# A change to a kernel

A Trainium2 kernel in raw Bass. Each change is traced through the code before it is run; then its result is given, and at the end why.

## The inputs

From the reference program:

~~~python
D_MODEL = 1024
BATCH = 1
SEQ = 1024
DEPTH = 1
HEAD_DIM = 64
SSM_WIDTH = 3 * D_MODEL // 8
FFT_WIDTH = D_MODEL // 4
ATT_WIDTH = D_MODEL - SSM_WIDTH - FFT_WIDTH
SSM_GROUP = 16
SSM_GROUPS = SSM_WIDTH // SSM_GROUP
SSM_STATE = 64
FFT_HEADS = FFT_WIDTH // HEAD_DIM
N_Q_HEADS = ATT_WIDTH // HEAD_DIM
N_KV_HEADS = 2
GQA_GROUP = N_Q_HEADS // N_KV_HEADS
KV_WIDTH = N_KV_HEADS * HEAD_DIM
IN_WIDTH = SSM_WIDTH + FFT_WIDTH + ATT_WIDTH + 2 * KV_WIDTH
WINDOW = 128
BLOCK = 128
KV_SPAN = 3 * BLOCK
D_FF = ((8 * D_MODEL // 3 + 255) // 256) * 256
DT_MIN = 1e-3
DT_MAX = 1e-1
RMS_EPS = 1e-6
NEG_INF = -1e30
PLE_DIM = 256
A_Q_HEADS = 8
A_KV_HEADS = 2
A_GROUP = A_Q_HEADS // A_KV_HEADS
A_WINDOW = 128
B_HEADS = 8
B_PATTERNS = ((128, 1), (512, 4), (2048, 16))
N_HEADS_TOTAL = A_Q_HEADS + B_HEADS
A_Q = A_Q_HEADS * HEAD_DIM
A_KV = A_KV_HEADS * HEAD_DIM
B_W = B_HEADS * HEAD_DIM
D_IN = A_Q + 2 * A_KV + 3 * B_W
D_MIX = A_Q + B_W
D_FF_2 = 2816
NUM_BUCKETS = 32
def setup_inputs(seed=0):
    out = dict(first_inputs(seed))
    for name, value in second_inputs(seed + 1).items():
        if name != "x":
            out[name + "_2"] = value
    return out
def setup_inputs(seed=0):
    import zlib
    import numpy as np
    out = dict(_drawn_inputs(seed))
    spreads = {}
    factors = {'b_ada': 2.981,
     'lam_re': 64.0,
     'log_dt': 24.352,
     'conv_b': 8.0,
     'ffn1_post_g_2': 3.534,
     'sinks_2': 8.0,
     'ffn2_pre_g_2': 3.091,
     'ffn2_post_g_2': 4.49,
     'ple_pre_g_2': 23.616,
     'lam_im': 8.0,
     'b_re': 8.0,
     'b_im': 8.0,
     'c_re': 8.0,
     'c_im': 8.0,
     'ple_post_g_2': 3.883}
    for name, (base, spread) in spreads.items():
        noise = np.random.default_rng([zlib.crc32(name.encode()), seed]).standard_normal(out[name].shape)
        drawn = base * np.exp(spread * noise) if base else spread * noise
        out[name] = __import__('jax').numpy.asarray(drawn.astype(out[name].dtype))
    for name, factor in factors.items():
        out[name] = (out[name] * factor).astype(out[name].dtype)
    return out
~~~

## The kernel

This version passes the check below. Parts that the changes do not touch are left out, as marked.

~~~python
from contextlib import ExitStack
import concourse.bass as bass
from concourse import mybir
F32, F32R = mybir.dt.float32, mybir.dt.float32r
ACT, ALU, AX = mybir.ActivationFunctionType, mybir.AluOpType, mybir.AxisListType
P = 128
KB = 1024
SBUF0 = 16512
SEQ, D, HD = 1024, 1024, 64
KT = D // P
TT = SEQ // P
FF = 2816
FT = FF // P
SSM_W, G, GC, NST, GSUB = 384, 24, 16, 64, 4
CH = 8
# ... lines 16 to 18 left out
NBUF = 3
# ... lines 20 to 41 left out
class Chain:
    def __init__(self, e, sem, base=0, passed=None):
        self.e, self.sem, self.base, self.passed, self.n = e, sem, base, passed, 0
    def then(self, ins):
        ins.then_inc(self.sem, 1)
        self.n += 1
        if self.passed:
            wait_alone(self.e, self.sem, self.base + self.n, self.passed)
        else:
            self.e.wait_ge(self.sem, self.base + self.n)
# ... lines 52 to 59 left out
def build(nc, t, out, last=6):
    ctx = ExitStack()
    with ctx:
        def at(name, shape, dt, off):
            return nc.alloc_sbuf_tensor_at(name, shape, dt, offset=SBUF0 + int(off))
        sems = {}
        def S(name):
            if name not in sems:
                sems[name] = ctx.enter_context(nc.semaphore(name))
            return sems[name]
        def dram(name, shape):
            return nc.dram_tensor(name, shape, F32, kind="Internal").ap()
        R1, R2, R3 = 88 * KB, 152 * KB, 200 * KB
# ... lines 73 to 81 left out
        act1 = at("act1", [P, SEQ], F32, R3)
        ident = at("ident", [P, P], F32, R3 + 4096)
        vec = at("vec", [P, 384], F32, R3 + 4608)
        mod = at("mod", [P, 48], F32, R3 + 6144)
        gain1 = at("gain1", [P, 32], F32, R3 + 6336)
# ... lines 87 to 93 left out
        xn = at("xn", [P, TT, D], F32, 0)
# ... lines 95 to 107 left out
        PS = ctx.enter_context(nc.psum_tensor("PS", [P, 8, 512], F32))
        PSr = PS[:].rearrange("p b n -> p (b n)")
# ... lines 110 to 118 left out
        G_GLU = seg("glu", "glu", t["w_glu"][0].rearrange("(k p) n -> p k n", p=P), 1)
# ... lines 120 to 129 left out
        for _ in range(2):
# ... lines 131 to 142 left out
        def load_chunk(e, kind, ap, i, g, b):
            wait_alone(e, S("w_used"), g + 1 - NBUF, S("idc"))
            dst = w_view(b, "cols" if kind == "pair" else kind, "raw")
            for h in range(2):
                if kind == "cols":
                    to, src = dst[:, 4 * h:4 * h + 4, :], ap[:, 4 * h:4 * h + 4, ds(i * 256, 256)]
                elif kind == "pair":
                    to, src = dst[:, :, h * P:h * P + P], ap[:, :, ds(i * P + h * FF, P)]
                elif kind == "rows":
                    to, src = dst[:, h, :], ap[ds(i, 1), :, h, :].rearrange("o p n -> p (o n)")
                else:
                    to, src = (dst[:, 0:2, :], ap[:, 0:2, :]) if h == 0 else (dst[:, 2, :], ap[:, 2, :])
# ... lines 155 to 161 left out
        def stream_split(e, first, end):
            def body(i, j, turn, g0, n, both=True):
                b = (g0 + j) % NBUF
                if both:
                    wait_alone(e, S(f"w_loaded{b}"), turn * 32 + 32 * ((g0 + j) // NBUF + 1), S("idc"))
                    e.tensor_copy(w_hi[b][:, 0:n], w_raw[b][:, 0:n]).then_inc(S("w_hi"), 1)
                wait_alone(e, S("w_hi"), i + (g0 + 1), S("idc"))
                e.tensor_tensor(w_lo[b][:, 0:n], w_raw[b][:, 0:n], w_hi[b][:, 0:n].bitcast(F32), ALU.subtract)\
                 .then_inc(S("w_split"), 1)
            end = min(end, g_end)
            if first <= G_DFT < end:
                stream_split(e, first, G_DFT)
                repeat(e, min(end, G_GLU) - G_DFT, NBUF, lambda i, j, turn: body(i, j, turn, G_DFT, 2048, False))
                first = min(end, G_GLU)
            if first <= G_GLU < end:
                stream_split(e, first, G_GLU)
                body(0, 0, 0, G_GLU, 3 * SSM_W)
                first = G_GLU + 1
            if first < end:
                repeat(e, end - first, NBUF, lambda i, j, turn: body(i, j, turn, first, 2048))
        rows_of = vector_rows(t)
        VC, r0 = {}, 0
        for name, ap in rows_of:
# ... lines 185 to 206 stand in the diff
            n = 0
            for name, ap in rows_of:
                r, done = VC[name], 0
                while done < ap.shape[0]:
                    k = min(ap.shape[0] - done, P - (r + done) % P)
                    e.dma_start(vrow[(r + done) % P:(r + done) % P + k, (r + done) // P, :],
                                ap[done:done + k, :]).then_inc(S("vr_ld"), 16)
                    done += k
                    n += 1
# ... lines 216 to 242 stand in the diff
                e.dma_start(sx[1][:, h * NST:(h + 1) * NST], t["lam_im"][0].rearrange("d g p -> (d g) p"))\
                 .then_inc(S("sp_ld"), 16)
            e.dma_start(ldt[:, 0:1], t["log_dt"][0].rearrange("d (g o) -> (d g) o", o=1)).then_inc(S("sp_ld"), 16)
# ... lines 246 to 308 stand in the diff
            e.wait_ge(S("sp_dt"), 1)
            ts = lambda o, i, s0, s1, *ops: ch.then(e.tensor_scalar(o, i, s0, s1, *ops))
            tt = lambda o, a, b, op: ch.then(e.tensor_tensor(o, a, b, op))
# ... lines 312 to 374 left out
            for k in range(2, CH + 1):
                r1, i1, r, i = pw[:, PR + 1, :], pw[:, PI + 1, :], pw[:, PR + k - 1, :], pw[:, PI + k - 1, :]
                tt(U, r, r1, ALU.mult)
                tt(V, i, i1, ALU.mult)
                tt(pw[:, PR + k, :], U, V, ALU.subtract)
                tt(U, r, i1, ALU.mult)
# ... lines 381 to 418 stand in the diff
        def prep_act_end(e):
            e.wait_ge(S("gr"), 1)
            e.dma_start(grow.rearrange("a (r c) -> (a r) c", c=P), gr16[:]).then_inc(S("gr_st"), 16)
        POST = [(post_m, grow[0], None, False), (post_f, grow[1], None, False),
# ... lines 423 to 438 left out
        def post_load_act(e, p):
            b, g, bias, _ = POST[p]
            src = t["x"][0] if p == 0 else xs
# ... lines 442 to 448 left out
        def post_sq_act(e, p, T):
            b, _, bias, half = POST[p]
            if bias is None:
                wait_rows(e, p, T)
                src = ys(T)
            else:
                e.wait_ge(S("n_y"), (p // 4) * 8 + T + 1)
                src = b.y[:]
# ... lines 457 to 461 left out
        def post_dve(e, p, T):
            b, _, bias, _ = POST[p]
            e.wait_ge(S("x_ld"), 16 * n_loads(p))
            src = ys(T)
            if bias is not None:
                if bias == "gate":
                    e.wait_ge(S("gs"), T + 1)
                    wait_rows(e, p, T)
                    e.tensor_tensor(b.y[:], src, gs[:, T % 4, :], ALU.mult).then_inc(S("n_y"), 1)
                else:
                    wait_rows(e, p, T)
                    e.tensor_tensor(b.y[:], src, b.bias[:], ALU.add).then_inc(S("n_y"), 1)
                src = b.y[:]
# ... lines 475 to 480 left out
            e.tensor_tensor(b.x[:, T, :], b.x[:, T, :], b.tmp[:], ALU.add).then_inc(S("n_x"), 1)
# ... lines 482 to 484 left out
            e.dma_start(dst[T * P:(T + 1) * P, :], POST[p][0].x[:, T, :]).then_inc(S("x_st"), 16)
        def norm_rows(n):
# ... lines 487 to 493 stand in the diff
            e.activation(act1[:], norm_rows(n)[:, T, :], ACT.Square, accum_out=stat[:, 3, T:T + 1]).then_inc(S("m_sq"), 1)
            e.wait_ge(S("m_sq"), n * 8 + T + 1)
            e.activation(stat[:, 4, T:T + 1], stat[:, 3, T:T + 1], ACT.Sqrt, bias=epsc[:, 0:1], scale=1.0 / D)\
# ... lines 497 to 500 left out
        def norm_scale_act(e, n, T):
            e.wait_ge(S("m_r"), n * 8 + T + 1)
            e.activation(xn[:, T, :], norm_rows(n)[:, T, :], ACT.Copy, scale=stat[:, 5, T:T + 1]).then_inc(S("m_xn"), 1)
        def norm_scale_dve(e, n, T):
            if n == 0:
                e.wait_ge(S("m_sq"), T + 1)
            e.tensor_scalar(xn[:, T, :], norm_rows(n)[:, T, :], stat[:, 5, T:T + 1], None, ALU.mult).then_inc(S("m_xd"), 1)
        def norm0_rows_dve(e):
            for T in range(TT):
                norm_r_dve(e, 0, T)
            e.wait_ge(S("m_r"), TT)
            for T in range(1, TT, 2):
                norm_scale_dve(e, 0, T)
        def norm_pe(e, n):
            for hf in range(2):
# ... lines 516 to 519 left out
                for k in range(KT):
                    q = n * 16 + hf * KT + k
                    if hf or k >= 4:
                        e.wait_ge(S("ht_f"), q - 3)
                        if n > 1:
                            e.wait_ge(S("ht_lo"), q - 3)
                    for i in range(4):
                        mm = e.transpose(PS[:, k % 4, i * P:(i + 1) * P], xn[:, hf * 4 + i, k * P:(k + 1) * P], ident[:])
                    mm.then_inc(S("ht_t"), 1)
# ... lines 529 to 535 stand in the diff
                if n > 1:
                    if q == 0:
# ... lines 538 to 542 left out
                wait(e, S("ht_lo"), n * 16 + q - 1)
# ... lines 544 to 558 left out
                e.tensor_tensor(h_lo[o], fold[q % 2][:], h_hi[o].bitcast(F32), ALU.subtract).then_inc(S("ht_lo"), 1)
# ... lines 560 to 604 left out
        def split_a(e, p, grp, m, j0, act):
            s0 = DN_S[p] + grp * 11
            b = (s0 + j0) % 3
            src = aT[:].rearrange("p (m k) n -> p m k n", k=2)[:, ds(m, 1), :, grp * 512:(grp + 1) * 512]\
# ... lines 609 to 734 left out
        def up_dve(e, f):
            def chunk(i, j, turn):
# ... lines 737 to 739 left out
                if f:
                    e.wait_ge(S("f_act"), i + (2 * FT + 1 + FT * (f - 1)))
                    e.tensor_tensor(a, act1[:], val, ALU.mult).then_inc(S("f_out"), 1)
# ... lines 743 to 751 left out
                e.wait_ge(S("f_gelu"), i + 1)
                e.wait_ge(S("f_tap"), i * 4 + 4)
# ... lines 754 to 767 stand in the diff
        Z2 += [(7 + c, "v", 0, 256, 4 * h, 4, P + 256 * c) for c in range(2) for h in range(2)]
        ZS = [(Z1, G_Z1), (Z2, G_Z2)]
# ... lines 770 to 790 stand in the diff
                e.wait_ge(S("z_lo"), z_count(z, w + 1, "qkv") + (len(Z_TO_DRAM[0]) if z else 0))
        def z_all_freed(e, z):
            for w in range(len(ZS[z][0]) - 4, len(ZS[z][0])):
                z_freed(e, z, w)
# ... lines 795 to 801 stand in the diff
                e.wait_ge(S("w_split"), g + 1)
                if w >= 4:
# ... lines 804 to 810 stand in the diff
                                   k == 0, k == KT - 1)
# ... lines 812 to 818 stand in the diff
                mm.then_inc(S("w_used") if end else S("z_rdy"), 1)
        def z_wait(e, z, c, end, inner):
            if end:
                e.wait_ge(S("w_used"), ZS[z][1] + c + 1)
            else:
                e.wait_ge(S("z_rdy"), inner + 1)
        def z_bias(z, kind, to):
            return 0.0 if z == 0 or kind == "v" else vcol("b_in", to if to < 5 else to + 1)
        def z_store(e, q, kind, to, width, t0, nt):
            e.wait_ge(S("z_lo"), q + 1)
            for st, dq, dv in ((zh, qkd[0], vd[0]), (zl, qkd[1], vd[1])):
# ... lines 830 to 832 left out
                else:
                    e.dma_start(dq[to * P:(to + 1) * P, :], st[q % 2][:].bitcast(F32)).then_inc(S(f"z_st{q % 2}"), 16)
        def z_act(e, z):
            if z:
                e.dma_start(vbias[:, 0:P], t["b_in_2"][0, 640:768].partition_broadcast(P)).then_inc(S("vb_ld"), 16)
                e.dma_start(vbias[:, P:640], t["b_in_2"][0, 1792:2304].partition_broadcast(P)).then_inc(S("vb_ld"), 16)
# ... lines 839 to 851 stand in the diff
                else:
                    wait(e, S(f"z_st{q % 2}"), 32 * (q // 2))
                    e.activation(zh[q % 2][:], src, ACT.Identity, bias=z_bias(z, kind, to)).then_inc(S("z_hi"), 1)
                    if due:
                        z_store(e, *due)
                    due = (q, kind, to, width, t0, nt)
            z_store(e, *due)
        def z_dve(e, z):
# ... lines 860 to 868 stand in the diff
                    e.wait_ge(S("z_lo"), q)
                    e.tensor_tensor(zv[:].rearrange("p (t n) -> p t n", t=nt), src.rearrange("p (t n) -> p t n", t=nt),
                                    vbias[:, to:to + width].unsqueeze(1).to_broadcast([P, nt, width]), ALU.add)\
                     .then_inc(S("z_vs"), 1)
                    e.wait_ge(S("z_hi"), q + 1)
                    e.tensor_tensor(zl[q % 2][:], zv[:], hi, ALU.subtract).then_inc(S("z_lo"), 1)
# ... lines 875 to 882 left out
        bd = at("bd", [P, 2, 2, P], F32, 62 * KB)
# ... lines 884 to 889 stand in the diff
            e.wait_ge(S("ff_ld"), 32)
# ... lines 891 to 904 left out
            for kt in range(TT):
# ... lines 906 to 909 left out
                for a in range(2):
                    for c in range(2):
                        cs = slice(c * P, (c + 1) * P)
                        mm = three(e, [PS[:, 2 * a + h, :] for h in range(2)], (fp_hi[:, kt, a, cs], fp_lo[:, kt, a, cs]),
# ... lines 914 to 919 stand in the diff
            e.wait_ge(S("w_hi"), g)
            e.activation(w_hi[g % NBUF][:], w_raw[g % NBUF][:], ACT.Copy).then_inc(S("w_hi"), 1)
        def fft_act(e):
# ... lines 923 to 926 left out
            for a in range(2):
                for c in range(2):
                    for h in range(2):
                        r = slice(h * HD, (h + 1) * HD)
                        e.activation(bd[r, a, c, h * HD:(h + 1) * HD], PS[r, 0, (a * 2 + c) * HD:(a * 2 + c + 1) * HD],
                                     ACT.Copy, scale=1.0 / 256).then_inc(S("ff_bd"), 1)
            for T in range(TT):
# ... lines 934 to 936 left out
                e.activation(fp_hi[:, T, :, :].rearrange("p a n -> p (a n)"), PS[:, 4 + T % 4, :], ACT.Copy).then_inc(S("ff_hi"), 1)
# ... lines 938 to 940 left out
            e.activation(y_hi[:, 3:5, :].rearrange("p a n -> p (a n)"), PSr[:, 0:2 * SEQ], ACT.Copy).then_inc(S("ff_y"), 1)
        def fft_dve(e):
            e.memset(bd[:], 0.0).then_inc(S("ff_bd"), 1)
            for T in range(TT):
# ... lines 945 to 953 stand in the diff
        ug = at("ug", [P, GSUB, CH, GC], F32, 24 * KB)
# ... lines 955 to 974 left out
        st4 = lambda q, n, d, g0: stn[:].rearrange("p q (d g) -> p q d g", d=2)[:, q:q + n, d, ds(g0, GSUB)]
        def ssm_turns(e, body):
            body(0, 0, 0)
# ... lines 978 to 983 stand in the diff
                wait(e, S("ss_ut"), i)
                e.activation(ug[:].rearrange("p g t c -> p t g c"),
                             u_nat[:].rearrange("p t (g c) -> p t g c", c=GC)[:, :, ds(g0, GSUB), :], ACT.Copy)\
# ... lines 987 to 992 left out
                e.activation(uT[:].rearrange("p g n -> p (g n)"), PS[:, 0, :], ACT.Copy).then_inc(S("ss_uc"), 1)
# ... lines 994 to 1005 left out
            for m in range(3):
                for h in range(2):
                    q = m * 2 + h
                    e.wait_ge(S("ss_yt"), q + 1)
                    src = PS[:, q % 2, :].rearrange("p (t n) -> p n t", t=4)
# ... lines 1011 to 1024 left out
        def ssm_sp(e):
            def turn_(i, j, turn):
# ... lines 1027 to 1029 left out
                wait_alone(e, S("ss_y"), i, S("idc"))
                for s in range(CH):
                    e.dma_start(mm_[s * GC:(s + 1) * GC, :, :],
                                kpd.rearrange("g c n -> c g n")[:, :, (7 - s) * GC:(7 - s) * GC + P]).then_inc(S("km"), 16)
                wait_alone(e, S("km"), i * 128 + 128, S("idc"))
            ssm_turns(e, turn_)
        def ssm_g(e, ch, d, g0, tmp):
# ... lines 1037 to 1039 left out
            b1, b2 = (bb[k][:].rearrange("p (d g) c -> p d g c", d=2)[:, d, ds(g0, GSUB), :]
                      .unsqueeze(2).to_broadcast([P, GSUB, CH, GC]) for k in range(2))
            g4 = [gs_[:, k, d].rearrange("p g (t c) -> p g t c", c=GC) for k in range(2)]
            for k, (x0, x1, op) in enumerate((((r, b1), (m, b2), ALU.add), ((m, b1), (r, b2), ALU.subtract))):
                for y, (a, b) in enumerate((x0, x1)):
                    ch.then(e.tensor_tensor(tmp[y][:, :, 0:CH, :], a, b, ALU.mult))
                ch.then(e.tensor_tensor(g4[k], tmp[0][:, :, 0:CH, :], tmp[1][:, :, 0:CH, :], op))
        def ssm_pool(e):
            e.wait_ge(S("ff_y2"), 1)
            one = Chain(e, S("ss_rf"))
            one.then(e.tensor_copy(rf[:, 0, 0, :], stn[:, C8, :]))
            one.then(e.tensor_copy(rf[:, 1, 0, :], stn[:, S8, :]))
            for k in range(6):
                c, s = rf[:, 0, k, :], rf[:, 1, k, :]
# ... lines 1054 to 1058 left out
            def turn_(i, j, turn):
                g0 = i * GSUB
                ch = Chain(e, S("ssp"), i * NPL, S("idc"))
                wait_alone(e, S("ss_gp"), i * 2, S("idc"))
                ssm_g(e, ch, 0, g0, gt)
                wait_alone(e, S("ssd"), (i - 1) * ND + 1, S("idc"))
# ... lines 1065 to 1256 left out
        sk = at("sk", [P, 14], F32, R3 + 7328)
# ... lines 1258 to 1340 left out
        def att_pe(e, s, a):
# ... lines 1342 to 1346 left out
            def scores(m):
                d, b, k0, k1, _ = s.units[m]
# ... lines 1349 to 1405 left out
        def att_act(e, s, a):
            n, g_, p_ = s.h0 * TT, s.h0 * 2, s.h0
            def exps(m):
                _, _, k0, k1, _ = s.units[m]
# ... lines 1410 to 1413 left out
            def high(m):
                _, b, _, _, chunks = s.units[m]
                _, kb0, _ = s.group(m // 4)
# ... lines 1417 to 1453 left out
        def att_dve(e, s, a):
            n, g_ = s.h0 * TT, s.h0 * 2
            e.wait_ge(S("sk_ld"), 32)
            def score(m):
                d, b, k0, k1, _ = s.units[m]
# ... lines 1459 to 1468 left out
            def low_(m):
                _, b, _, _, chunks = s.units[m]
                _, kb0, _ = s.group(m // 4)
# ... lines 1472 to 1514 left out
        nsk = at("nsk", [P, 14], F32, R3 + 6720)
# ... lines 1516 to 1558 left out
        with nc.Block() as block:
            @block.sync
            def _(e):
# ... lines 1562 to 1571 left out
                stream_load(e, G_PLE[0] + NBUF, g_end)
                e.wait_ge(S("x_st"), 16 * TT * last)
# ... lines 1574 to 1580 stand in the diff
                stream_split(e, G_OUT1[0] + 2, G_OUT2[0] + 2)
                att_pool(e, att_ab, mem_ab)
                stream_split(e, G_OUT2[0] + 2, g_end)
            @block.tensor
            def _(e):
# ... lines 1586 to 1606 left out
                if last > 5:
                    norm_pe(e, 5)
# ... lines 1609 to 1626 stand in the diff
                out_act(e, 0)
                for f, p in ((0, 1), (1, 2)):
                    if last > p:
# ... lines 1630 to 1638 left out
                if last > 5:
                    ple_act(e)
            @block.vector
# ... lines 1642 to 1647 stand in the diff
                att_dve(e, att_bi, mem_bi)
                out_dve(e, 0)
# ... lines 1650 to 1704 left out
~~~

## The check

Each version is built for the chip and then run in the instruction-level simulator with its race detector on. The run must end, and the outputs must be finite and agree with the reference within bounds. A version can fail by a data race, a semaphore race, a deadlock, NaN or inf, wrong values, a read of memory that it has not written, or a refusal by the build. The simulator fills memory that was never written with NaN and refuses most reads of bytes that still belong to an earlier tile.

## Change 1, to the kernel above

~~~diff
--- before.py
+++ after.py
@@ -185,22 +185,24 @@
             VC[name] = r0
             r0 += ap.shape[0]
         NV = r0
-        vrow = at("vrow", [P, 3, P], F32, R1)
-        ada = [at(f"ada{b}", [P, 4, D], F32, 32 * KB + b * 16 * KB) for b in range(2)]
-        cz = at("cz", [P, KT, 6, 6], F32, R1 + 2 * KB)
-        mod6 = at("mod6", [6, D], F32, R1 + 4 * KB)
+        vrow = at("vrow", [P, 3, P], F32, 50 * KB)
+        ada = [at(f"ada{i}", [P, D], F32, R1 + i * 4 * KB) for i in range(16)]
+        acc = [at(f"acc{i}", [P, D], F32, 32 * KB + i * 4 * KB) for i in range(2)]
+        lw = [act1, at("lw1", [P, D], F32, 84 * KB)]
+        lacc = at("lacc", [P, D], F32, 28 * KB)
+        cst = at("cst", [P, 8], F32, R3 + 6784)
+        sgn, ones = cst[:, 0:2], cst[:, 2:3]
         NQ = 23
         WR, WI, RHO, C8, S8, PR, PI, PRD, PID = 0, 1, 2, 3, 4, 5, 14, 23, 32
-        pw = at("pw", [2 * G, NQ, P], F32, R1 + 28 * KB)
-        sx = [at(f"sx{i}", [2 * G, P], F32, R1 + 40 * KB + i * 512) for i in range(20)]
-        ldt = at("ldt", [2 * G, 2], F32, R1 + 51 * KB)
-        crow = [at(f"crow{i}", [P, 3, P], F32, R1 + 52 * KB + i * 1536) for i in range(2)]
-        braw = [at(f"braw{i}", [P, 2, G, GC], F32, R1 + 55 * KB + i * 3 * KB) for i in range(2)]
+        pw = at("pw", [2 * G, NQ, P], F32, 32 * KB)
+        sx = [at(f"sx{i}", [2 * G, P], F32, 64 * KB + i * 512) for i in range(15)]
+        ldt = at("ldt", [2 * G, 2], F32, 50 * KB + 1536)
+        crow = [at(f"crow{i}", [P, 3, P], F32, 60 * KB + i * 1536) for i in range(2)]
+        braw = [at(f"braw{i}", [P, 2, G, GC], F32, 44 * KB + i * 3 * KB) for i in range(2)]
         stn = at("stn", [P, 41, 2 * G], F32, 64 * KB)
         bb = [at(f"bb{i}", [P, 2 * G, GC], F32, 72 * KB + i * 3 * KB) for i in range(2)]
         cc = [at(f"cc{i}", [P, SSM_W], F32, 78 * KB + i * 1536) for i in range(2)]
-        sgn = at("sgn", [P, 2], F32, 81 * KB)
-        btmp = [at(f"btmp{i}", [P, 2 * G, GC], F32, R1 + 40 * KB + i * 3 * KB) for i in range(2)]
+        btmp = at("btmp", [P, 2 * G, GC], F32, 81 * KB)
         gcol = lambda i: gain1[:, i:i + 1]
         vcol = lambda name, i: vec[:, VC[name] + i:VC[name] + i + 1]
         def rows_dma(e):
@@ -216,27 +218,22 @@
             return n
         def prep_sp(e):
             n = rows_dma(e)
+            w = t["w_ada"][0].rearrange("(k p) n -> k p n", p=P)
+            for i in range(16):
+                v, k = (1, 0)[i // 8], i % 8
+                e.dma_start(ada[i][:], w[k, :, v * D:(v + 1) * D]).then_inc(S(f"ada_ld{i // 4}"), 16)
             stream_load(e, 0, NBUF)
-            w = t["w_ada"][0].rearrange("(h k p) n -> h p k n", p=P, h=2)
-            for c in range(12):
-                if c >= 2:
-                    e.wait_ge(S("ada_mm"), c - 1)
-                for k in range(4):
-                    e.dma_start(ada[c % 2][:, k, :], w[c % 2, :, k, (c // 2) * D:(c // 2 + 1) * D])\
-                     .then_inc(S(f"ada_ld{c % 2}"), 16)
-                if c == 1:
-                    e.dma_start(xn[:], t["x"][0].rearrange("(t p) n -> p t n", p=P)).then_inc(S("x0_ld"), 16)
             return n
         N_VR = sum(-(-(VC[n] % P + ap.shape[0]) // P) for n, ap in rows_of)
         def prep_pool(e):
             ch = Chain(e, S("idc"))
             ch.then(e.memset(ident[:], 0.0))
+            ch.then(e.memset(ones, 1.0))
             for r, v in ((slice(0, NST), 1.0), (slice(NST, P), -1.0)):
                 ch.then(e.memset(sgn[r, 0:1], v))
                 ch.then(e.memset(sgn[r, 1:2], -v))
             ch.then(e.affine_select(out=ident[:], in_=ident[:], compare_op=ALU.not_equal, fill=1.0, base=0,
                                     pattern=[[-1, P]], channel_multiplier=1))
-        def prep_act(e):
             for h in range(2):
                 e.dma_start(sx[0][:, h * NST:(h + 1) * NST], t["lam_re"][0].rearrange("d g p -> (d g) p"))\
                  .then_inc(S("sp_ld"), 16)
@@ -246,63 +243,104 @@
             cr, ci = (t[n][0].rearrange("g c p -> (g c) p").rearrange("(m r) p -> r m p", r=P) for n in ("c_re", "c_im"))
             for k, pair in enumerate(((cr, ci), (ci, cr))):
                 for h in range(2):
-                    e.dma_start(crow[k][:, :, h * NST:(h + 1) * NST], pair[h]).then_inc(S("sp_ld"), 16)
+                    e.dma_start(crow[k][:, :, h * NST:(h + 1) * NST], pair[h]).then_inc(S("c_ld"), 16)
             for k, pair in enumerate((("b_re", "b_im"), ("b_im", "b_re"))):
                 for h in range(2):
                     for d in range(2):
                         e.dma_start(braw[k][h * NST:(h + 1) * NST, d, :, :],
-                                    t[pair[h]][0, d].rearrange("g p c -> p g c")).then_inc(S("sp_ld"), 16)
+                                    t[pair[h]][0, d].rearrange("g p c -> p g c")).then_inc(S("b_ld"), 16)
+            e.dma_start(sk[:, 0:6], t["sink"][0].partition_broadcast(P)).then_inc(S("sk_ld"), 16)
+            e.dma_start(sk[:, 6:14], t["sinks_2"][0].partition_broadcast(P)).then_inc(S("sk_ld"), 16)
+        def late_load(e, i):
+            v, k = 2 + i // 8, i % 8
+            e.dma_start(lw[i % 2][:], t["w_ada"][0][k * P:(k + 1) * P, v * D:(v + 1) * D]).then_inc(S(f"lw_ld{i % 2}"), 16)
+        def late_pool(e, v):
+            if v == 2:
+                e.wait_ge(S("ht_lo"), 16)
+                late_load(e, 0)
+                late_load(e, 1)
+            else:
+                e.wait_ge(S("mod_mm"), v)
+            for k in range(KT):
+                i = (v - 2) * 8 + k
+                e.wait_ge(S(f"lw_ld{i % 2}"), 16 * (i // 2 + 1))
+                if k == 0:
+                    e.tensor_scalar(lacc[:], lw[i % 2][:], vcol("c", k), None, ALU.mult).then_inc(S("lacc"), 1)
+                else:
+                    e.scalar_tensor_tensor(lacc[:], lw[i % 2][:], vcol("c", k), lacc[:], ALU.mult, ALU.add)\
+                     .then_inc(S("lacc"), 1)
+                e.wait_ge(S("lacc"), i + 1)
+                if i + 2 < 32:
+                    late_load(e, i + 2)
+        def prep_act(e):
+            for i in range(4):
+                e.dma_start(xn[:, 2 * i:2 * i + 2, :], t["x"][0].rearrange("(t p) n -> p t n", p=P)[:, 2 * i:2 * i + 2, :])\
+                 .then_inc(S(f"x0_ld{i}"), 16)
+        def prep_exp_act(e):
             e.wait_ge(S("sp_ld"), 16 * N_SP)
             e.activation(ldt[:, 1:2], ldt[:, 0:1], ACT.Exp).then_inc(S("sp_dt"), 1)
-        N_SP = 5 + 4 + 8
+        N_SP = 5
+        def mod_pe(e, src, out):
+            for n in range(KT):
+                mm = e.matmul(out[:, n:n + 1], src[:, n * P:(n + 1) * P], ones, start=True, stop=True)
+            mm.then_inc(S("mod_mm"), 1)
         def prep_pe(e):
             e.wait_ge(S("vr_ld"), 16 * N_VR)
-            e.wait_ge(S("idc"), 6)
+            e.wait_ge(S("idc"), 7)
             for m in range(3):
                 k = min(P, NV - m * P)
-                mm = e.transpose(PS[:, 0, m * P:m * P + k], vrow[0:k, m, :], ident[0:k, 0:k])
+                mm = e.transpose(PS[:, 6, m * P:m * P + k], vrow[0:k, m, :], ident[0:k, 0:k])
             mm.then_inc(S("vc_t"), 1)
-            for c in range(12):
-                e.wait_ge(S("cz"), 7)
-                e.wait_ge(S(f"ada_ld{c % 2}"), 64 * (c // 2 + 1))
-                for k in range(4):
-                    for h in range(2):
-                        mm = e.matmul(PS[0:6, 6 + h, :], cz[:, (c % 2) * 4 + k, c // 2, :], ada[c % 2][:, k, h * 512:(h + 1) * 512],
-                                      start=c == 0 and k == 0, stop=c == 11 and k == 3)
-                mm.then_inc(S("ada_mm"), 1)
-                if c == 3:
-                    e.wait_ge(S("sp_ld"), 16 * N_SP)
-                    for i in range(2):
-                        for m in range(3):
-                            mm = e.transpose(PS[:, 4 + i, m * P:(m + 1) * P], crow[i][:, m, :], ident[:])
-                    mm.then_inc(S("c_t"), 1)
-            e.wait_ge(S("pw"), 1)
-            e.wait_ge(S("cc"), 2)
-            for q in range(NQ):
-                mm = e.transpose(PS[:, 2 + q // 10, (q % 10) * 48:(q % 10) * 48 + 48], pw[:, q, :], ident[0:48, 0:48])
-            mm.then_inc(S("pw_t"), 1)
-            e.wait_ge(S("md6"), 1)
+            e.wait_ge(S("c_ld"), 64)
+            for i in range(2):
+                for m in range(3):
+                    mm = e.transpose(PS[:, 4 + i, m * P:(m + 1) * P], crow[i][:, m, :], ident[:])
+            mm.then_inc(S("c_t"), 1)
+            for i in range(2):
+                e.wait_ge(S("ada_c"), 8 * i + 8)
+                mod_pe(e, acc[i], PS[:, 7, i * 8:i * 8 + 8])
+        def gates_pe(e):
+            e.wait_ge(S("gain"), 4)
+            e.transpose(PS[0:16, 5, 0:P], gain1[:, 16:32], ident[:]).then_inc(S("gr_t"), 1)
+        def ada_dve(e, i):
             for k in range(KT):
-                mm = e.transpose(PS[:, 1, k * 6:(k + 1) * 6], mod6[:, k * P:(k + 1) * P], ident[0:6, 0:6])
-            mm.then_inc(S("md_t"), 1)
-            e.wait_ge(S("mod"), 5)
-            e.transpose(PS[0:16, 5, 0:P], gain1[:, 16:32], ident[:]).then_inc(S("gr_t"), 1)
+                if k % 4 == 0:
+                    e.wait_ge(S(f"ada_ld{i * 2 + k // 4}"), 64)
+                if k == 0:
+                    e.tensor_scalar(acc[i][:], ada[i * 8][:], vcol("c", 0), None, ALU.mult).then_inc(S("ada_c"), 1)
+                else:
+                    e.wait_ge(S("ada_c"), 8 * i + k)
+                    e.scalar_tensor_tensor(acc[i][:], ada[i * 8 + k][:], vcol("c", k), acc[i][:], ALU.mult, ALU.add)\
+                     .then_inc(S("ada_c"), 1)
+        def mod_dve(e, n, v, src):
+            e.wait_ge(S("mod_mm"), n)
+            e.tensor_tensor(mod[:, v * 8:v * 8 + 8], src, vec[:, VC["b_ada"] + v * 8:VC["b_ada"] + v * 8 + 8], ALU.add)\
+             .then_inc(S("mod_v"), 1)
+        def gain_pre_dve(e, i, v, g):
+            e.scalar_tensor_tensor(gain1[:, i * 8:i * 8 + 8], mod[:, v * 8:v * 8 + 8], 1.0,
+                                   vec[:, VC[g]:VC[g] + 8], ALU.add, ALU.mult).then_inc(S("gain"), 1)
         def prep_dve(e):
             for i in range(2):
                 e.memset(junk[:, i:i + 1], 0.0).then_inc(S("f_out"), 1)
-            e.wait_ge(S("sk_ld"), 32)
-            e.tensor_scalar(nsk[:], sk[:], -1.0, None, ALU.mult).then_inc(S("nsk"), 1)
             e.wait_ge(S("f_out"), 2)
             e.memset(epsc[:, 0:1], EPS).then_inc(S("eps"), 1)
             e.memset(epsc[:, 1:2], 4 * EPS).then_inc(S("eps"), 1)
             e.wait_ge(S("vc_t"), 1)
-            e.tensor_copy(vec[:, 0:NV], PS[:, 0, 0:NV]).then_inc(S("vc"), 1)
-            e.wait_ge(S("idc"), 6)
-            e.memset(cz[:], 0.0).then_inc(S("cz"), 1)
-            e.wait_ge(S("cz"), 1)
+            e.tensor_copy(vec[:, 0:NV], PS[:, 6, 0:NV]).then_inc(S("vc"), 1)
             e.wait_ge(S("vc"), 1)
-            for v in range(6):
-                e.tensor_copy(cz[:, :, v, v], vec[:, VC["c"]:VC["c"] + KT]).then_inc(S("cz"), 1)
+            ada_dve(e, 0)
+            norm0_rows_dve(e)
+            e.wait_ge(S("c_t"), 1)
+            e.tensor_scalar(cc[0][:], PS[:, 4, 0:SSM_W], sgn[:, 0:1], None, ALU.mult).then_inc(S("cc"), 1)
+            e.tensor_scalar(cc[1][:], PS[:, 5, 0:SSM_W], -1.0, None, ALU.mult).then_inc(S("cc"), 1)
+            ada_dve(e, 1)
+            for i, v in ((0, 1), (1, 0)):
+                mod_dve(e, i + 1, v, PS[:, 7, i * 8:i * 8 + 8])
+            e.wait_ge(S("mod_v"), 2)
+            gain_pre_dve(e, 0, 1, "g_pre_mix")
+        def chain_dve(e):
+            e.wait_ge(S("sk_ld"), 32)
+            e.tensor_scalar(nsk[:], sk[:], -1.0, None, ALU.mult).then_inc(S("nsk"), 1)
             ch = Chain(e, S("spd"))
             lre, lim = sx[0][:], sx[1][:]
             X, TH, Q, Y, A, B, W2, T0, T1, M = (sx[i][:] for i in range(2, 12))
@@ -381,38 +419,37 @@
                 tt(V, i, r1, ALU.mult)
                 tt(pw[:, PI + k, :], U, V, ALU.add)
             e.memset(junk[:, 0:1], 0.0).then_inc(S("pw"), 1)
-            e.wait_ge(S("c_t"), 1)
-            e.tensor_scalar(cc[0][:], PS[:, 4, 0:SSM_W], sgn[:, 0:1], None, ALU.mult).then_inc(S("cc"), 1)
-            e.tensor_scalar(cc[1][:], PS[:, 5, 0:SSM_W], -1.0, None, ALU.mult).then_inc(S("cc"), 1)
+        def pw_dve(e, half, src):
+            e.wait_ge(S("pw_t"), half + 1)
+            for b in range(2) if half == 0 else range(1):
+                q = 20 * half + 10 * b
+                k = min(10, NQ - q)
+                e.tensor_copy(stn[:, q:q + k, :], src[:, 512 * b:512 * b + 48 * k].rearrange("p (q n) -> p q n", n=48))\
+                 .then_inc(S("pw_ev"), 1)
+        def tables_dve(e):
+            ch = Chain(e, S("spb"))
+            tt = lambda o, a, b, op: ch.then(e.tensor_tensor(o, a, b, op))
+            e.wait_ge(S("pw_ev"), 3)
+            e.wait_ge(S("b_ld"), 128)
             ch.then(e.tensor_scalar(braw[1][:], braw[1][:], sgn[:, 1:2], None, ALU.mult))
-            e.wait_ge(S("pw_t"), 1)
-            for b in range(3):
-                k = min(10, NQ - 10 * b)
-                ch.then(e.tensor_copy(stn[:, 10 * b:10 * b + k, :], PS[:, 2 + b, 0:48 * k].rearrange("p (q n) -> p q n", n=48)))
             for k in range(CH + 1):
                 ch.then(e.tensor_copy(stn[:, PRD + k, :], stn[:, PR + CH - k, :]))
                 ch.then(e.tensor_copy(stn[:, PID + k, :], stn[:, PI + CH - k, :]))
             wr, wi = (stn[:, q, :].unsqueeze(2).to_broadcast([P, 2 * G, GC]) for q in (WR, WI))
             b1, b2 = (braw[i][:].rearrange("p d g c -> p (d g) c") for i in range(2))
-            tt(btmp[0][:], b1, wr, ALU.mult)
-            tt(btmp[1][:], b2, wi, ALU.mult)
-            tt(bb[0][:], btmp[0][:], btmp[1][:], ALU.add)
-            tt(btmp[0][:], b2, wr, ALU.mult)
-            tt(btmp[1][:], b1, wi, ALU.mult)
-            tt(bb[1][:], btmp[0][:], btmp[1][:], ALU.subtract)
-            norm0_rows_dve(e)
-            e.wait_ge(S("ada_mm"), 12)
-            e.tensor_copy(mod6[:], PSr[0:6, 3072:4096]).then_inc(S("md6"), 1)
-            e.wait_ge(S("md_t"), 1)
-            e.tensor_tensor(mod[:].rearrange("p (v k) -> p k v", v=6), PS[:, 1, 0:48].rearrange("p (k v) -> p k v", v=6),
-                            vec[:, VC["b_ada"]:VC["b_ada"] + 48].rearrange("p (v k) -> p k v", v=6), ALU.add).then_inc(S("mod"), 1)
-            e.wait_ge(S("mod"), 1)
-            for i, (v, g) in enumerate(((1, "g_pre_mix"), (4, "g_pre_ffn"))):
-                e.scalar_tensor_tensor(gain1[:, i * 8:i * 8 + 8], mod[:, v * 8:v * 8 + 8], 1.0,
-                                       vec[:, VC[g]:VC[g] + 8], ALU.add, ALU.mult).then_inc(S("mod"), 1)
+            tt(bb[0][:], b1, wr, ALU.mult)
+            tt(btmp[:], b2, wi, ALU.mult)
+            tt(bb[0][:], bb[0][:], btmp[:], ALU.add)
+            tt(bb[1][:], b2, wr, ALU.mult)
+            tt(btmp[:], b1, wi, ALU.mult)
+            tt(bb[1][:], bb[1][:], btmp[:], ALU.subtract)
+        def gates_dve(e):
+            mod_dve(e, 6, 5, PS[:, 4, 0:8])
+            e.wait_ge(S("mod_v"), 6)
+            gain_pre_dve(e, 1, 4, "g_pre_ffn")
             for i, (v, g) in enumerate(((2, "g_post_mix"), (5, "g_post_ffn"))):
                 e.tensor_tensor(gain1[:, 16 + i * 8:24 + i * 8], mod[:, v * 8:v * 8 + 8], vec[:, VC[g]:VC[g] + 8],
-                                ALU.mult).then_inc(S("mod"), 1)
+                                ALU.mult).then_inc(S("gain"), 1)
             e.wait_ge(S("gr_t"), 1)
             e.tensor_copy(gr16[:], PS[0:16, 5, 0:P]).then_inc(S("gr"), 1)
         gr16 = at("gr16", [16, P], F32, R3 + 6816)
@@ -487,7 +524,7 @@
             return xn if n == 0 else POST[n - 1][0].x
         def norm_sq_act(e, n, T):
             if n == 0:
-                e.wait_ge(S("x0_ld"), 16)
+                e.wait_ge(S(f"x0_ld{T // 2}"), 16)
                 e.wait_ge(S("eps"), 2)
             else:
                 e.wait_ge(S("n_x"), (n - 1) * 8 + T + 1)
@@ -529,7 +566,7 @@
         def norm_out_act(e, n):
             g, s = NORM[n]
             if n == 0:
-                e.wait_ge(S("mod"), 5)
+                e.wait_ge(S("gain"), 1)
             for q in range(16):
                 k = q % KT
                 e.wait_ge(S("ht_t"), n * 16 + q + 1)
@@ -754,14 +791,17 @@
                 e.tensor_tensor(a, act1[:], a, ALU.mult).then_inc(S("f_out"), 1)
             repeat(e, FT, 6, chunk)
         u_nat = at("u_nat", [P, CH, SSM_W], F32, 32 * KB)
-        fT = at("fT", [P, 2, SEQ], F32, 44 * KB)
+        fT = at("fT", [P, 2, SEQ], F32, 52 * KB)
         zh = [at(f"zh{i}", [P, SEQ], F32R, i * 4 * KB) for i in range(2)]
         zl = [at(f"zl{i}", [P, SEQ], F32R, 8 * KB + i * 4 * KB) for i in range(2)]
         zv = at("zv", [P, SEQ], F32, 16 * KB)
         vbias = at("vbias", [P, 640], F32, 60 * KB)
-        Z1 = [(0, "u", 0, 256, 0, 4, 0), (0, "u", 0, 256, 4, 4, 0), (1, "u", 0, P, 0, 8, 256), (1, "f", P, P, 0, 0, 0),
-              (2, "f", 0, P, 0, 0, 1), (2, "q", P, P, 0, 0, 0), (3, "q", 0, P, 0, 0, 1), (3, "q", P, P, 0, 0, 2),
-              (4, "k", 0, P, 0, 0, 3), (4, "v", P, P, 0, 8, 0)]
+        Z1 = [(0, "u", 0, P, 0, 0, 0), (0, "u", P, P, 0, 0, 1), (1, "u", 0, P, 0, 0, 2), (1, "f", P, P, 0, 0, 0),
+              (2, "f", 0, P, 0, 0, 1), (2, "q", P, P, 0, 0, 0), (3, "q", 0, P, 0, 0, 1), (3, "m", 0, P, 0, 0, 2),
+              (3, "q", P, P, 0, 0, 2), (4, "p", 0, P, 0, 0, 0), (4, "k", 0, P, 0, 0, 3), (4, "m", 0, P, 0, 0, 3),
+              (4, "p", 0, P, 0, 0, 1), (4, "t", 0, P, 0, 8, 0), (4, "t", 0, P, 0, 8, 1), (4, "v", P, P, 0, 8, 0),
+              (4, "t", 0, P, 0, 8, 2), (4, "m", 0, P, 0, 0, 4)]
+        u_tr = at("u_tr", [P, 3, SEQ], F32, 16 * KB)
         Z2 = [(0, "q", 0, P, 0, 0, 0), (0, "q", P, P, 0, 0, 1), (1, "q", 0, P, 0, 0, 2), (1, "q", P, P, 0, 0, 3),
               (2, "k", 0, P, 0, 0, 4), (2, "v", P, P, 0, 8, 0)]
         Z2 += [(3 + r // 2, "q" if r < 4 else "k", r % 2 * P, P, 0, 0, 5 + r) for r in range(8)]
@@ -770,21 +810,25 @@
         Z_TO_DRAM = [[w for w, s in enumerate(slots) if s[1] in "qkv"] for slots, _ in ZS]
         def z_slots(z):
             slots, _ = ZS[z]
-            inner, kept = 0, 0
-            if z:
-                inner = sum(1 for w, s in enumerate(Z1) if not (w + 1 == len(Z1) or Z1[w + 1][0] != s[0]))
-                kept = len(Z_TO_DRAM[0])
+            own = [[w for w, s in enumerate(slots_) if s[1] not in "mp"] for slots_, _ in ZS]
+            last = lambda k, w: max(x for x in own[k] if ZS[k][0][x][0] == ZS[k][0][w][0]) == w
+            inner = sum(not last(k, w) for k in range(z) for w in own[k])
+            kept = sum(len(Z_TO_DRAM[k]) for k in range(z))
             for w, s in enumerate(slots):
-                end = w + 1 == len(slots) or slots[w + 1][0] != s[0]
+                end = s[1] not in "mp" and last(z, w)
                 yield w, s, end, inner, kept
-                inner += not end
+                inner += s[1] not in "mp" and not end
                 kept += s[1] in "qkv"
         def z_count(z, w, kinds):
             return sum(1 for k, s in enumerate(ZS[z][0]) if k < w and s[1] in kinds)
         def z_freed(e, z, w):
             kind = ZS[z][0][w][1]
-            if kind in "uf":
-                e.wait_ge(S("z_uf"), z_count(z, w + 1, "uf"))
+            if kind in "uft":
+                e.wait_ge(S("z_uf"), z_count(z, w + 1, "uft"))
+            elif kind == "m":
+                e.wait_ge(S("mod_v"), 2 + z_count(z, w + 1, "m"))
+            elif kind == "p":
+                e.wait_ge(S("pw_ev"), z_count(z, w + 1, "p") + 1)
             elif z and kind == "v":
                 e.wait_ge(S("z_vs"), z_count(z, w + 1, "v"))
             else:
@@ -795,7 +839,7 @@
         def z_pe(e, z):
             slots, g0 = ZS[z]
             e.wait_ge(S("ht_lo"), 16 * (1 if z == 0 else 4))
-            for w, (c, kind, c0, width, t0, nt, _), end, _, _ in z_slots(z):
+            for w, (c, kind, c0, width, t0, nt, to), end, _, _ in z_slots(z):
                 g = g0 + c
                 b = g % NBUF
                 o = w % 4 * SEQ
@@ -804,7 +848,22 @@
                     z_freed(e, z, w - 4)
                 wh, wl = w_view(b, "cols", "hi"), w_view(b, "cols", "lo")
                 cs = slice(c0, c0 + width)
-                if nt == 0:
+                if kind == "t":
+                    e.wait_ge(S("z_uf"), to + 1)
+                    for T in range(CH):
+                        mm = e.transpose(PSr[:, o + T * P:o + (T + 1) * P], u_tr[:, to, T::CH], ident[:])
+                elif kind == "m":
+                    e.wait_ge(S("lacc"), 8 * (to - 1))
+                    mod_pe(e, lacc, PSr[:, o:o + 8])
+                    continue
+                elif kind == "p":
+                    e.wait_ge(S("pw"), 1)
+                    for i in range(20 if to == 0 else NQ - 20):
+                        mm = e.transpose(PSr[:, o + i // 10 * 512 + i % 10 * 48:o + i // 10 * 512 + i % 10 * 48 + 48],
+                                         pw[:, 20 * to + i, :], ident[0:48, 0:48])
+                    mm.then_inc(S("pw_t"), 1)
+                    continue
+                elif nt == 0:
                     for k in range(KT):
                         mm = three(e, [PSr[:, o + h * 512:o + h * 512 + 512] for h in range(2)], (wh[:, k, cs], wl[:, k, cs]),
                                    [(h_hi[:, k, h * 512:(h + 1) * 512], h_lo[:, k, h * 512:(h + 1) * 512]) for h in range(2)],
@@ -812,7 +871,7 @@
                 else:
                     for i in range(nt):
                         T = t0 + i
-                        pos = slice(T, SEQ, CH) if kind == "u" else slice(T * P, (T + 1) * P)
+                        pos = slice(T * P, (T + 1) * P)
                         for k in range(KT):
                             mm = three(e, [PSr[:, o + i * width:o + (i + 1) * width]], (h_hi[:, k, pos], h_lo[:, k, pos]),
                                        [(wh[:, k, cs], wl[:, k, cs])], k == 0, k == KT - 1)
@@ -839,13 +898,17 @@
             due = None
             for w, (c, kind, c0, width, t0, nt, to), end, inner, q in z_slots(z):
                 src = PSr[:, w % 4 * SEQ:(w % 4 + 1) * SEQ]
+                if kind in "mp":
+                    continue
                 if z and kind == "v":
                     e.wait_ge(S("z_vs"), z_count(z, w + 1, "v"))
                     src = zv[:]
                 else:
                     z_wait(e, z, c, end, inner)
                 if kind == "u":
-                    e.activation(u_nat[:, t0:t0 + nt, to:to + width], src.rearrange("p (t n) -> p t n", t=nt), ACT.Copy)\
+                    e.activation(u_tr[:, to, :], src, ACT.Copy).then_inc(S("z_uf"), 1)
+                elif kind == "t":
+                    e.activation(u_nat[:, :, to * P:(to + 1) * P], src.rearrange("p (t n) -> p t n", t=nt), ACT.Copy)\
                      .then_inc(S("z_uf"), 1)
                 elif kind == "f":
                     e.activation(fT[:, to, :], src, ACT.Copy).then_inc(S("z_uf"), 1)
@@ -860,9 +923,13 @@
             if z:
                 e.wait_ge(S("vb_ld"), 32)
             for w, (c, kind, c0, width, t0, nt, to), end, inner, q in z_slots(z):
+                src = PSr[:, w % 4 * SEQ:(w % 4 + 1) * SEQ]
+                if kind == "m":
+                    mod_dve(e, to + 1, to, src[:, 0:8])
+                if kind == "p":
+                    pw_dve(e, to, src)
                 if kind not in "qkv":
                     continue
-                src = PSr[:, w % 4 * SEQ:(w % 4 + 1) * SEQ]
                 hi = zh[q % 2][:].bitcast(F32)
                 if z and kind == "v":
                     z_wait(e, z, c, end, inner)
@@ -884,6 +951,7 @@
         fp_hi = at("fp_hi", [P, TT, 2, 2 * P], F32R, R1 + 16 * KB)
         fp_lo = at("fp_lo", [P, TT, 2, 2 * P], F32R, R1 + 48 * KB)
         def fft_loads(e):
+            e.wait_ge(S("c_t"), 1)
             e.dma_start(cd[:], t["dft_head"]).then_inc(S("ff_ld"), 16)
             e.dma_start(wf[:], t["w_fft"][0].rearrange("(a h) d e -> (h d) a e", h=2)).then_inc(S("ff_ld"), 16)
         def fft_pe(e):
@@ -914,6 +982,9 @@
                                    [(wh[:, c, h * 512:(h + 1) * 512], wl[:, c, h * 512:(h + 1) * 512]) for h in range(2)],
                                    kt == 0 and c == 0, kt == TT - 1 and c == 1)
                 mm.then_inc(S("w_used"), 1)
+            e.wait_ge(S("lacc"), 32)
+            mod_pe(e, lacc, PS[:, 4, 0:8])
+            gates_pe(e)
         def dft_high(e, kt):
             g = G_DFT + kt
             e.wait_ge(S(f"w_loaded{g % NBUF}"), 32 * (g // NBUF + 1))
@@ -945,9 +1016,11 @@
                 e.wait_ge(S("ff_hi"), T + 1)
                 e.tensor_tensor(fp_lo[:, T, :, :].rearrange("p a n -> p (a n)"), PS[:, 4 + T % 4, :],
                                 fp_hi[:, T, :, :].rearrange("p a n -> p (a n)").bitcast(F32), ALU.subtract).then_inc(S("ff_lo"), 1)
+            tables_dve(e)
             e.wait_ge(S("ff_y"), 1)
             e.tensor_tensor(y_lo[:, 3:5, :].rearrange("p a n -> p (a n)"), PSr[:, 0:2 * SEQ],
                             y_hi[:, 3:5, :].rearrange("p a n -> p (a n)").bitcast(F32), ALU.subtract).then_inc(S("ff_y2"), 1)
+            gates_dve(e)
         q1 = GSUB * P
         y_nat = at("y_nat", [P, CH, SSM_W], F32, 0)
         yT = at("yT", [P, 3, SEQ], F32, 12 * KB)
@@ -978,6 +1051,7 @@
             body(1, 1, 0)
             repeat(e, TURNS - 2, 2, lambda i, j, turn: body(i + 2, j, turn))
         def ssm_act(e):
+            e.wait_ge(S("ff_y2"), 1)
             e.dma_start(drow[:], t["d_skip"][0].partition_broadcast(P)).then_inc(S("ss_ld"), 16)
             def turn_(i, j, turn):
                 g0 = i * GSUB
@@ -1574,7 +1648,14 @@
             @block.gpsimd
             def _(e):
                 prep_pool(e)
-                stream_split(e, 0, G_GLU)
+                stream_split(e, 0, NBUF)
+                late_pool(e, 2)
+                stream_split(e, 3, 4)
+                late_pool(e, 3)
+                stream_split(e, 4, 5)
+                late_pool(e, 4)
+                late_pool(e, 5)
+                stream_split(e, 5, G_GLU)
                 ssm_pool(e)
                 stream_split(e, G_GLU, G_OUT1[0] + 2)
                 att_pool(e, att_bi, mem_bi)
@@ -1609,18 +1690,17 @@
                     ple_pe(e)
             @block.scalar
             def _(e):
-                e.dma_start(sk[:, 0:6], t["sink"][0].partition_broadcast(P)).then_inc(S("sk_ld"), 16)
-                e.dma_start(sk[:, 6:14], t["sinks_2"][0].partition_broadcast(P)).then_inc(S("sk_ld"), 16)
                 prep_act(e)
                 for T in range(TT):
                     norm_sq_act(e, 0, T)
                 for T in range(0, TT, 2):
                     norm_scale_act(e, 0, T)
-                prep_act_end(e)
+                prep_exp_act(e)
                 norm_out_act(e, 0)
                 fft_loads(e)
                 z_act(e, 0)
                 fft_act(e)
+                prep_act_end(e)
                 ssm_act(e)
                 e.wait_ge(S("sk_ld"), 32)
                 att_act(e, att_bi, mem_bi)
@@ -1642,6 +1722,7 @@
             def _(e):
                 prep_dve(e)
                 norm_out_dve(e, 0)
+                chain_dve(e)
                 z_dve(e, 0)
                 fft_dve(e)
                 ssm_dve(e)
~~~

### Trace

1. Hunks, in order.
- Layout: `vrow`, `pw`, `sx`, `ldt`, `crow`, `braw` move below 88 KB; `ada` becomes 16 tiles of 4 KB from R1; `acc`, `lw`, `lacc`, `cst` are new; `sx` shrinks from 20 tiles to 15 and `btmp` to one.
- `prep_sp`, `prep_pool`, `prep_act`: loads are redistributed over `ada_ld0..3`, `x0_ld0..3`, `c_ld`, `b_ld`, `sp_ld`; `late_pool` uses `lw_ld`, `lacc`.
- `prep_pe`, `prep_dve`: banks 4, 5, 6, 7; `mod_mm`, `ada_c`, `mod_v`, `gain`.
- The chain is split into `chain_dve`, `pw_dve`, `tables_dve`, `gates_dve`.
- `Z1` gains slots "t", "m", "p"; `u_tr` is new; `fT` moves.
- fft, ssm and the engine bodies are reordered to match.

2. Space in the constant area. `nsk` ends at 6720+56=6776; `cst` is 6784 to 6816; `gr16` is 6816 to 7328, where `sk` starts. These fit exactly. `vrow` ends at 50 KB+1536, where `ldt` begins; `braw` is 44 to 50 KB; `fT` is 52 to 60 KB; `crow` is 60 to 63 KB. No overlap is found there. Whether the omitted chain lines index past `sx[14]` is not visible.

3. Are the reused bytes ordered?
- `pw` (32 to 43.5 KB) overwrites `acc`. VectorE first waits `mod_mm` 2, after the PE reads.
- `stn` (64 to 71.7 KB) overwrites `sx`. `pw_dve` waits `pw_t`, which PE raises only after `pw`, the end of the chain.
- `u_nat` (32 to 44 KB) overwrites `pw`. ACT first writes it for slot 13, after `z_rdy`, and PE issues slot 13 after slot 12, the second "p". The Trainium skill's TensorE page states that matmuls complete in program order, so those reads are over.
- `bd` at 62 KB overlaps `crow[1]`, but the same VectorE already passed `c_t` 1. `fft_loads` now waits `c_t` too.

4. Constants: `idc` counts identity memset 1, ones 1, sgn 4, select 1, total 7, matching `e.wait_ge(S("idc"), 7)`. `N_SP = 5` is the four lambda halves plus `log_dt`. `c_ld` gets 4 DMAs, 64; `b_ld` gets 8, 128. `ada_ld0` is 4 DMAs, and the wait is for the full 64, so no partial count is used.

5. Could the late products deadlock against the weight stream? Pool splits chunks 0 to 2, then `late_pool(2)` waits `ht_lo` 16 and makes `lacc` 8. It splits chunk 3, then waits `mod_mm` 3. PE reaches slot 7 ("m", to=2) after slot 6 of chunk 3, with `w_split` 4 and `lacc` 8 available, and raises `mod_mm` to 3. `late_pool(3)` makes 16; chunk 4 is split; slots 9 and 10 pass; slot 11 waits 16 and raises 4. `late_pool(4)` makes 24; slot 17 waits 24 and raises 5. `late_pool(5)` makes 32, and `fft_pe` raises 6 at its end. DFT splits follow `late_pool(5)`, which waits only `mod_mm` 5. The order closes without a cycle.

6. `lw` reuse: load i+2 is issued after `e.wait_ge(S("lacc"), i + 1)`, so the reader has finished. For i=0, 14, 31 the waits on `lw_ld` are 16, 128, 256, each semaphore having one load in flight. `lacc` is overwritten for v=3 only after `mod_mm` 3. `lacc` itself lies over `xn`, whose reads precede `ht_lo` 16.

7. `Z1` frees: slot 11 frees slot 7, `mod_v` 2+1=3. Slot 13 frees the first "p", `pw_ev` 1+1=2, which equals its two copies. Slot 16 frees the second, 3. Slot 15 frees slot 11 at `mod_v` 4. Chunk 4's last own slot is 16, so `w_used` is raised once; "m" and "p" leave by `continue` before that increment. The ACT loop skips the same kinds. The counts agree, and "t" waits `z_uf` 1, 2, 3, raised by the three "u" copies.

8. Gates: `gain` goes 1 in prep, then 2, 3, 4 in `gates_dve`; `gates_pe` waits 4. `mod_v` reaches 6 before they run. `prep_act_end` after `fft_act` waits `gr`, whose producers do not wait for ACT beyond `ff_y`. No cycle.

9. PSUM in `prep_pe`: `mod_pe(e, acc[i], PS[:, 7, i * 8:i * 8 + 8])` runs for i=0 and i=1. Both results lie in bank 7, columns 0 to 7 and 8 to 15. Each matmul is a single start-and-stop group, so clearing bits harms no sum.

10. May VectorE read bank 7 while PE writes its second half? PE's second group waits `ada_c` 16, the completion of the last product in `ada_dve(e, 1)`. VectorE's next instruction is `mod_dve(e, 1, 1, PS[:, 7, 0:8])`, guarded by `e.wait_ge(S("mod_mm"), n)` with n=1. That value was raised by the first group, so the wait is already met. At the same event, therefore, PE starts eight matmuls into columns 8 to 15 and VectorE starts reading columns 0 to 7, on all partitions.

11. Does another line order them? The second `mod_dve` waits `mod_mm` 2, but it comes after the first read. PE waits on no `mod_v` before its second group. `ada_c` 16 orders earlier VectorE work before PE, not this read. The intervening `norm0_rows_dve` and `cc` work precede `ada_dve(1)` and add no separation. The Trainium skill's PSUM page says that two engines in one bank and quadrant collide even at disjoint columns, and that semaphores must guard by bank.

12. Other bank pairs: vector rows use bank 6, read after `vc_t`; `cc` reads banks 4 and 5 after `c_t`. Every "m" and "p" slot takes a bank pair only after the slot four before it is freed, and is read after its increment. In `gates_dve` bank 4 is read after `mod_mm` 6, and the transpose goes to bank 5. Later use of banks 4 and 5, and of `lacc`'s bytes, by the ssm stage is in omitted lines.

13. The slot, count and deadlock checks close. What remains is bank 7: an unordered TensorE write and VectorE read, released by the same completion. It is met early, before any output is wrong. The forecast is a PSUM bank conflict reported as a data race; some doubt stays because the columns are disjoint and the overlap depends on how the detector treats the bank.

Verdict before the run: it fails with a data race (chance of passing: 42 in 100).

### Result

The version was refused by the build.

~~~text
ValueError: I-1334: Engine Pool is invalid for TensorScalarPtr instruction. Must be DVE. A scalar_tensor_tensor runs only on the Vector engine (DVE), and the compiler refuses the program. Use nc.vector.scalar_tensor_tensor
  line 1782, in kernel: build(nc, t, out)
  line 1648, in build: @block.gpsimd
  line 1652, in _: late_pool(e, 2)
  line 270, in late_pool: e.scalar_tensor_tensor(lacc[:], lw[i % 2][:], vcol("c", k), lacc[:], ALU.mult, ALU.add)\
~~~

## Trying a fix

The message refuses `scalar_tensor_tensor` on Pool: it becomes TensorScalarPtr there, and a `scalar_tensor_tensor` runs only on DVE. The block calls `late_pool(e, 2)`; its k=0 `tensor_scalar` is accepted, and k=1 reaches the added line 270. The repair here supplies the multiply and the add as separate Pool instructions with a completion wait between them. Scaling `lw` in place needs no bytes, and `lacc` must still rise once per product. The other printed `scalar_tensor_tensor` calls that the change adds run on VectorE. Steps 10 and 11 also hold: at `ada_c` 16 PE may write bank 7 while VectorE reads it after `mod_mm` 1. Bank 6 is free by `ada_c` 8, since VectorE waited for `vc` 1, so the first result goes there.

~~~diff
--- before.py
+++ after.py
@@ -268,6 +268,7 @@
                     e.tensor_scalar(lacc[:], lw[i % 2][:], vcol("c", k), None, ALU.mult).then_inc(S("lacc"), 1)
                 else:
-                    e.scalar_tensor_tensor(lacc[:], lw[i % 2][:], vcol("c", k), lacc[:], ALU.mult, ALU.add)\
-                     .then_inc(S("lacc"), 1)
+                    e.tensor_scalar(lw[i % 2][:], lw[i % 2][:], vcol("c", k), None, ALU.mult).then_inc(S("lw_mul"), 1)
+                    e.wait_ge(S("lw_mul"), i - (v - 2))
+                    e.tensor_tensor(lacc[:], lacc[:], lw[i % 2][:], ALU.add).then_inc(S("lacc"), 1)
                 e.wait_ge(S("lacc"), i + 1)
                 if i + 2 < 32:
@@ -299,5 +300,5 @@
             for i in range(2):
                 e.wait_ge(S("ada_c"), 8 * i + 8)
-                mod_pe(e, acc[i], PS[:, 7, i * 8:i * 8 + 8])
+                mod_pe(e, acc[i], PS[:, 6 + i, 0:8])
         def gates_pe(e):
             e.wait_ge(S("gain"), 4)
@@ -336,5 +337,5 @@
             ada_dve(e, 1)
             for i, v in ((0, 1), (1, 0)):
-                mod_dve(e, i + 1, v, PS[:, 7, i * 8:i * 8 + 8])
+                mod_dve(e, i + 1, v, PS[:, 6 + i, 0:8])
             e.wait_ge(S("mod_v"), 2)
             gain_pre_dve(e, 0, 1, "g_pre_mix")
~~~

Both Pool instructions are elementwise, and the k=0 form was already accepted. `lw_mul` reaches 7(v-2)+k, which equals i-(v-2); `lacc` keeps its counts, and each reload still follows the add. The z slots reuse banks 6 and 7 only after `ht_lo` 16, behind both reads. The risks are one more semaphore and faults that the early refusal hid, in the omitted chain indices, the small stream loops or the ssm stage's banks. Chance of passing: 62 in 100.

The patched version failed with a data race.

~~~text
RaceCondition: Single-core race (core 0)
WRITE(rft_173) without proper synchronization with prior op READ(lacc_108) which is PE instruction #1003, but this WRITE is only synchronized with PE instructions through #996.
Prior Instruction I-3784 :  PE Matmult out=[dt.float32@PS_set+2054:[[4096, 128], [1, 1]]] in=[dt.float32@cst_109_set+2:[[8, 128], [1, 1]], dt.float32@lacc_108_set+768:[[1024, 128], [1, 128]]] start_tensor_calc=True stop_tensor_calc=True tile_size=(128, 128) tile_position=(0, 0) 
Current Instruction I-1555 :  PL TensorTensor wait:S[ss_rf]>=2 out=[dt.float32@rft_173_set:[[96, 128], [1, 48]]] in=[dt.float32@rf_172_set+336:[[672, 128], [1, 48]], dt.float32@rf_172_set+336:[[672, 128], [1, 48]]] op=AluOpType.mult  update:S[ss_rf]++1
~~~

### A second try, on top of the first

The first fault is gone: the build accepts the Pool pair, and a fault that it hid now shows. PE #1003 (I-3784) is column 6 of the last `mod_pe(e, lacc, PS[:, 4, 0:8])`: `PS_set+2054` is bank 4, column 6, and `lacc_108_set+768` is row slice 6. Pool's I-1555, waiting `ss_rf` 2, writes `rft_173` over these bytes. `ssm_pool` waits only `ff_y2` 1, which follows the FFT matmuls, whereas the change appended the product after them, so Pool knows PE only through #996. Pool must see `mod_mm` 6, raised by column 7, before its scratch writes. ACT has `gr` 1 behind that product. The same tail lets VectorE read bank 5 into `gr16` with PE free to run on; a later `ssm` write there is likely, so PE takes `gr` 1 first.

~~~diff
--- before.py
+++ after.py
@@ -987,4 +987,5 @@
             mod_pe(e, lacc, PS[:, 4, 0:8])
             gates_pe(e)
+            e.wait_ge(S("gr"), 1)
         def dft_high(e, kt):
             g = G_DFT + kt
@@ -1122,4 +1123,5 @@
         def ssm_pool(e):
             e.wait_ge(S("ff_y2"), 1)
+            e.wait_ge(S("mod_mm"), 6)
             one = Chain(e, S("ss_rf"))
             one.then(e.tensor_copy(rf[:, 0, 0, :], stn[:, C8, :]))
~~~

`mod_mm` 6 completes after every read of `lacc`, and Pool has already raised the `lacc` 32 that PE needs, so its wait closes no cycle. `gr` needs `gr_t`, `ff_y2` and table work, all of which depend on PE only before its new wait. The race should vanish. What remains is another reuse of moved bytes by a left-out line of the ssm stage, SyncE's loads first of all, or a value fault not yet reached. Chance of passing: 66 in 100.

The patched version passed the check.

The run confirms that the race on `lacc` is gone; the patched version was not run on a chip. The `mod_mm` 6 wait cures it. The `gr` wait rests on a guess at left-out `ssm` lines, was not tested alone, and adds order the printed lines do not require. `gates_pe` already waits `gain` 4, which VectorE raises after `tables_dve` and the gate products, so the new wait only keeps PE from running on until its transpose into bank 5 and VectorE's copy of that bank into `gr16` are complete. "row slice 6" is wrong: `lacc_108_set+768` starts column slice 6, on all partitions.

## Why change 1 failed

The rule that decides the build comes from its message: this fused multiply-add belongs to the Vector engine alone. Before the change the printed Pool code issued no such instruction, and all the modulation products ran on PE.

The second rule is that a wait covers only the work ordered before the increment it counts. The change put a PE read of `lacc` after the matmuls that lead to `ff_y2`, so that wait no longer covered all PE reads of bytes that `ssm_pool` reuses.

On a chip. The build refuses this version, so no program exists and nothing reaches a chip.

The trace in hindsight. Steps 5 and 6 visited `late_pool` and checked only its semaphores and its buffer reuse. Neither asked whether its fused instruction is legal on Pool. The printed code shows that it goes to `@block.gpsimd`, while the printed Pool code outside `late_pool` uses `tensor_copy`, `tensor_tensor`, `memset` and `affine_select`, and the other printed `scalar_tensor_tensor` calls sit in VectorE functions. That was a cue for doubt; the rule itself is in the message.

Steps 9 to 11 found that `mod_mm` 1 lets VectorE read bank 7 while the second `mod_pe` may write it. The patched version does not have that overlap: it uses `PS[:, 6 + i, 0:8]`, banks 6 and 7. Whether the race check would have reported it was not tested, because the build refused the version before any run, and the first try already separated the banks.

Step 13 is false where it says that what remains is bank 7: the illegal Pool instruction also remained, and the build met it first, so the forecast of a data race missed the result. The race on `lacc` remained too. Step 12 left that to omitted lines, though the printed start of `ssm_pool` waits only `ff_y2` and the printed end of `fft_pe` reads `lacc` later. The overlap of the bytes themselves became known from the message of the first try.

To carry over. When a change moves work to another engine, as here multiply-accumulate work onto GpSimd, check each instruction name against the engine that issues it before tracing semaphores: `scalar_tensor_tensor` is refused on Pool, so it has to be issued on VectorE, as the message advises, or split as here into `tensor_scalar` and `tensor_tensor` with a wait between them. When a change appends a read to the end of a stage, check that whoever reuses those bytes is ordered after that read, directly or through another wait, and not only after an earlier point of the stage.
